# A change to a kernel

A Trainium2 kernel in Tile. Each change is traced through the code before it is run; then its result is given, and at the end why.

## The inputs

From the reference program:

~~~python
D_MODEL = 1024
BATCH = 1
SEQ = 512
DEPTH = 1
SSD_EXPAND = 2
D_SSD = SSD_EXPAND * D_MODEL
SSD_HEADDIM = 64
SSD_HEADS = D_SSD // SSD_HEADDIM
SSD_GROUPS = 8
SSD_STATE = 128
SSD_CONV = 4
SSD_CHUNK = 128
D_XBC = D_SSD + 2 * SSD_GROUPS * SSD_STATE
POOL_WINDOWS = (2, 4, 8, 16)
POOL_GROUPS = len(POOL_WINDOWS)
D_POOL = D_MODEL
POOL_GDIM = D_POOL // POOL_GROUPS
N_BRANCHES = 2
SPLIT_OFFSETS = (D_SSD, D_SSD + D_XBC, D_SSD + D_XBC + SSD_HEADS, D_SSD + D_XBC + SSD_HEADS + D_POOL)
D_IN_PROJ = D_SSD + D_XBC + SSD_HEADS + D_POOL + N_BRANCHES * D_MODEL
N_EXPERTS = 64
TOP_K = 8
N_EXPERT_GROUPS = 8
EXPERTS_PER_GROUP = N_EXPERTS // N_EXPERT_GROUPS
TOPK_GROUPS = 4
D_EXPERT = 256
D_SHARED = 256
ROUTED_SCALE = 2.5
MOE_BLOCK = 128
N_ADA = 6
EPS = 1e-6
kernel_name = 'hybrid_ssd_pool_moe_block'
~~~

The reference program's inputs, by name, type and shape:

~~~text
x: float32 [1, 512, 1024]
c: float32 [1, 1024]
w_ada: float32 [1, 1024, 6144]
b_ada: float32 [1, 6144]
norm_mix_g: float32 [1, 1024]
w_in: float32 [1, 1024, 9248]
conv_w: float32 [1, 4, 4096]
conv_b: float32 [1, 4096]
dt_bias: float32 [1, 32]
A_log: float32 [1, 32]
D_skip: float32 [1, 32]
ssd_norm_g: float32 [1, 2048]
pool_w: float32 [1, 4, 256, 256]
pool_scale: float32 [1, 1024]
w_br_ssd: float32 [1, 2048, 1024]
w_br_pool: float32 [1, 1024, 1024]
w_out: float32 [1, 1024, 1024]
norm_ffn_g: float32 [1, 1024]
w_router: float32 [1, 1024, 64]
router_bias: float32 [1, 64]
we_gate: float32 [1, 64, 1024, 256]
we_up: float32 [1, 64, 1024, 256]
we_down: float32 [1, 64, 256, 1024]
ws_gate: float32 [1, 1024, 256]
ws_up: float32 [1, 1024, 256]
ws_down: float32 [1, 256, 1024]
final_norm_g: float32 [1024]
~~~

## The kernel

This version passes the check below. Parts that the changes do not touch are left out, as marked.

~~~python
from contextlib import ExitStack
import numpy as np
import concourse.bass as bass
import concourse.bacc as bacc
import concourse.tile as tile
from concourse import mybir
from concourse.bass_utils import run_bass_kernel_spmd
from concourse.masks import make_identity
from concourse._compat import with_exitstack
F32 = mybir.dt.float32
F32R = mybir.dt.float32r
BF16 = mybir.dt.bfloat16
# ... lines 13 to 15 left out
AX = mybir.AxisListType
PSUM = bass.MemoryType.PSUM
DRAM = bass.MemoryType.DRAM
P = 128
T = 512
NT = 4
D = 1024
NK = 8
H = 32
G = 8
E = 64
EPS = 1e-6
OFF_Z, OFF_X, OFF_B, OFF_C, OFF_DT, OFF_XP, OFF_G = 0, 2048, 4096, 5120, 6144, 6176, 7200
WINDOWS = (2, 4, 8, 16)
class Ctx:
    pass
def split(k, raw, h, l):
    nc = k.nc
    nc.scalar.copy(h, raw)
    nc.vector.tensor_sub(l, raw, h.bitcast(F32))
def load_unit(k, pairs, n=2048):
    nc = k.nc
    raw = k.raw.tile([P, 2048], F32, name="raw", tag="raw")[:, :n]
    for view, src in pairs:
        nc.sync.dma_start(view(raw), src)
    h = k.hp.tile([P, 2048], F32R, name="wh", tag="wh")[:, :n]
    l = k.lp.tile([P, 2048], F32R, name="wl", tag="wl")[:, :n]
    split(k, raw, h, l)
    return h, l
def mm3(k, out, sh, sl, mh, ml, first, last):
    nc = k.nc
    nc.tensor.matmul(out, sh, mh, start=first, stop=False)
    nc.tensor.matmul(out, sh, ml, start=False, stop=False)
    nc.tensor.matmul(out, sl, mh, start=False, stop=last)
def rsqrt_mean(k, out, ss, n):
    nc = k.nc
    nc.gpsimd.tensor_scalar(out, ss, 1.0 / n, EPS, op0=ALU.mult, op1=ALU.add)
    nc.gpsimd.tensor_tensor(out, out, k.mhalf[:, :out.shape[1]], op=ALU.pow)
def constants(k):
    nc, cp, a = k.nc, k.const, k.a
    k.ident = cp.tile([P, P], F32, name="ident")
    make_identity(nc, k.ident)
# ... lines 58 to 62 left out
    nc.gpsimd.affine_select(k.triU, k.ones, pattern=[[1, P]], compare_op=ALU.is_ge, fill=0.0, base=0, channel_multiplier=-1)
    k.sufL = cp.tile([P, P], F32, name="sufL")
    nc.gpsimd.affine_select(k.sufL, k.ones, pattern=[[-1, P]], compare_op=ALU.is_gt, fill=0.0, base=0, channel_multiplier=1)
# ... lines 66 to 75 left out
    nc.gpsimd.iota(rec, pattern=[[1, 16]], base=1, channel_multiplier=0, allow_small_or_imprecise_dtypes=True)
    k.rec = cp.tile([P, 16], F32, name="recip")
    nc.vector.reciprocal(k.rec, rec)
    def rowb(src, n, name):
        t = cp.tile([P, n], F32, name=name)
        nc.gpsimd.dma_start(t, src.partition_broadcast(P))
        return t
    k.g1 = cp.tile([P, 8], F32, name="g1")
    with nc.allow_non_contiguous_dma(reason="small per-channel parameters"):
        nc.gpsimd.dma_start(k.g1, a.b_ada[0, 2048:3072].rearrange("(b p) -> p b", p=P))
    k.dtb = rowb(a.dt_bias[0], H, "dtb")
    k.negA = rowb(a.A_log[0], H, "negA")
    k.dsk = rowb(a.D_skip[0], H, "dsk")
def conv_params(k, pool, ps):
# ... lines 90 to 93 left out
    nc.tensor.transpose(t[:, :P], cwr, k.ident)
# ... lines 95 to 98 left out
    nc.tensor.transpose(t[:, :32], cbr, k.ident[:32, :32])
    nc.vector.tensor_copy(k.cb, t[:, :32])
def ada_acc(k, acc, u):
    nc = k.nc
    w = k.raw.tile([P, 2048], F32, name="raw", tag="raw")
    wv = w.rearrange("p (k f) -> p k f", k=NK)
    nc.sync.dma_start(wv, k.a.w_ada[0].rearrange("(p k) f -> p k f", k=NK)[:, :, u * 256:(u + 1) * 256])
    nc.vector.tensor_scalar(acc, wv[:, 0, :], k.cact[:, 0:1], None, op0=ALU.mult)
    for i in range(1, NK):
        nc.vector.scalar_tensor_tensor(acc, wv[:, i, :], k.cact[:, i:i + 1], acc, op0=ALU.mult, op1=ALU.add)
def ada_row(k, u):
# ... lines 110 to 112 left out
    if u < 12:
        ps = k.tr.tile([P, 512], F32, name="tr", tag="tr")
        for i in range(2):
            nc.tensor.matmul(ps[:, i:i + 1], acc[:, i * P:(i + 1) * P], k.ones[:, 0:1], start=True, stop=True)
        c = slice((u - 8) * 2, (u - 8) * 2 + 2)
        nc.vector.tensor_add(k.g1[:, c], ps[:, :2], k.g1[:, c])
# ... lines 119 to 121 left out
    ps = k.tr.tile([P, 512], F32, name="tr", tag="tr")
# ... lines 123 to 125 left out
    nc.gpsimd.dma_start(k.modrow[:, (u - 8) * 256:(u - 7) * 256], row)
def z_tile(k, t, h, l, zs, n):
    nc = k.nc
    ps = k.mm.tile([P, 512], F32, name="mm", tag="mm")
    ts_ = slice(t * P, (t + 1) * P)
    for kk in range(NK):
        mm3(k, ps[:, :n], k.uh[:, kk, ts_], k.ul[:, kk, ts_], h[:, kk, :], l[:, kk, :], kk == 0, kk == NK - 1)
# ... lines 133 to 135 left out
def prologue(k, pool):
# ... lines 137 to 146 left out
    for t in range(NT):
        x = pool.tile([P, D], F32, name="xin", bufs=4)
        nc.scalar.dma_start(x, a.x[0, t * P:(t + 1) * P, :])
        xs.append(x)
    constants(k)
    conv_params(k, pool, k.tr)
    ss = pool.tile([P, NT], F32, name="pss")
    inv = pool.tile([P, NT], F32, name="pinv")
    xT = pool.tile([P, NK, T], F32, name="xT")
    sq = pool.tile([P, D], F32, name="psq")
    for t in range(NT):
        nc.scalar.activation(sq, xs[t], AF.Square, accum_out=ss[:, t:t + 1])
        rsqrt_mean(k, inv[:, t:t + 1], ss[:, t:t + 1], D)
        nc.vector.tensor_scalar(xs[t], xs[t], inv[:, t:t + 1], None, op0=ALU.mult)
        xv = xs[t].rearrange("p (q k) -> p k q", k=NK)
        for hf in range(2):
            ps = k.tr.tile([P, 512], F32, name="tr", tag="tr")
            for q in range(4):
                nc.tensor.transpose(ps[:, q * P:(q + 1) * P], xv[:, hf * 4 + q, :], k.ident)
            nc.scalar.copy(xT[:, hf * 4:hf * 4 + 4, t * P:(t + 1) * P], ps.rearrange("p (q t) -> p q t", q=4))
# ... lines 167 to 171 left out
    for s in range(2):
        for kk in range(NK):
            nc.tensor.matmul(cols[:, s * NK + kk:s * NK + kk + 1], accv[:, s, kk, :], k.ones[:, 0:1], start=True, stop=True)
# ... lines 175 to 177 left out
    nc.vector.scalar_tensor_tensor(acol, mod[:, 8:16], 1.0, gcol, op0=ALU.add, op1=ALU.mult)
    for kk in range(NK):
        uf = pool.tile([P, T], F32, name="uf", bufs=2)
        nc.vector.tensor_scalar(uf, xT[:, kk, :], acol[:, kk:kk + 1], mod[:, kk:kk + 1], op0=ALU.mult, op1=ALU.add)
        split(k, uf, k.uh[:, kk, :], k.ul[:, kk, :])
# ... lines 183 to 188 left out
    split(k, z0, z0h, z0l)
    k.zs0 = k.zp.tile([P, NT, 256], F32, name="zs", tag="zs")
# ... lines 191 to 195 left out
    nc.vector.scalar_tensor_tensor(e, v, -1.0, v, op0=ALU.mult, op1=ALU.min)
    nc.scalar.activation(e, e, AF.Exp)
    w = pool.tile([P, n], F32, name="spw")
    nc.vector.tensor_scalar(w, e, 2.0, None, op0=ALU.add)
    nc.vector.reciprocal(w, w)
# ... lines 201 to 204 left out
    nc.vector.tensor_scalar(s, w2, 2.0 / 17, 2.0 / 15, op0=ALU.mult, op1=ALU.add)
    for d in (13, 11, 9, 7, 5, 3, 1):
        nc.vector.tensor_mul(s, s, w2)
        nc.vector.tensor_scalar(s, s, 2.0 / d, None, op0=ALU.add)
    nc.vector.tensor_mul(s, s, w)
    nc.vector.scalar_tensor_tensor(v, v, 0.0, s, op0=ALU.max, op1=ALU.add)
    nc.scalar.activation(k.negA, k.negA, AF.Exp)
    av = pool.tile([P, NT, H], F32, name="av")
    nc.vector.scalar_tensor_tensor(av, k.dt, -1.0, k.negA[:, None, :].to_broadcast([P, NT, H]), op0=ALU.mult, op1=ALU.mult)
# ... lines 214 to 217 left out
    ps = k.tr.tile([P, 512], F32, name="tr", tag="tr")
# ... lines 219 to 222 left out
def conv_block(k, ps, blk, out):
    nc = k.nc
    cv = k.wk.tile([P, T], F32, name="cv", bufs=2)
    nc.scalar.activation(cv, ps, AF.Identity, bias=k.cb[:, blk:blk + 1], scale=k.cw[:, 96 + blk:97 + blk])
    for sft in (1, 2, 3):
        j = 3 - sft
        nc.vector.scalar_tensor_tensor(cv[:, sft:], ps[:, :T - sft], k.cw[:, j * 32 + blk:j * 32 + blk + 1], cv[:, sft:],
                                       op0=ALU.mult, op1=ALU.add)
    nc.scalar.activation(out, cv, AF.Silu)
def project_T(k, wh, wl, sl):
    ps = k.mm.tile([P, 512], F32, name="mm", tag="mm")
    for kk in range(NK):
        mm3(k, ps, wh[:, kk, sl], wl[:, kk, sl], k.uh[:, kk, :], k.ul[:, kk, :], kk == 0, kk == NK - 1)
# ... lines 236 to 247 left out
def branch_out(k, wrows, yh, yl, acc, first):
    nc = k.nc
    vj = lambda t: t.rearrange("p (j d) -> p j d", j=2)
    wh, wl = load_unit(k, [(vj, wrows.rearrange("(p j) d -> p j d", j=2))])
    wh, wl = vj(wh), vj(wl)
    for db in range(8):
        ps = k.mm.tile([P, 512], F32, name="mm", tag="mm")
        for j in range(2):
            sl = slice(db * P, (db + 1) * P)
            mm3(k, ps, wh[:, j, sl], wl[:, j, sl], yh[:, j, :], yl[:, j, :], j == 0, j == 1)
        if first:
            nc.scalar.copy(acc[:, db, :], ps)
# ... lines 260 to 263 left out
def ssd_project(k, g, r):
    nc, wk = k.nc, k.wk
    xh, xl = w_in_unit(k, OFF_X + g * 256)
    bh, bl = w_in_unit2(k, OFF_B + g * 128, OFF_C + g * 128)
    r.xsT = wk.tile([P, 2, T], F32, name="xsT", bufs=2)
    for m in range(2):
        conv_block(k, project_T(k, xh, xl, slice(m * P, (m + 1) * P)), 2 * g + m, r.xsT[:, m, :])
# ... lines 271 to 273 left out
    conv_block(k, project_T(k, bh, bl, slice(0, P)), 16 + g, r.BT)
    yield
    conv_block(k, project_T(k, bh, bl, slice(P, 2 * P)), 24 + g, r.CT)
# ... lines 277 to 279 left out
    else:
        zh, zl = w_in_unit(k, OFF_Z + g * 256)
        r.zs = k.zp.tile([P, NT, 256], F32, name="zs", tag="zs")
# ... lines 283 to 286 left out
def ssd_scan(k, g, r):
    nc, wk = k.nc, k.wk
    h4 = slice(4 * g, 4 * g + 4)
# ... lines 290 to 293 left out
    for hf in range(2):
        ps = k.tr.tile([P, 512], F32, name="tr", tag="tr")
        for q in range(2):
            t = hf * 2 + q
            for m in range(2):
                nc.tensor.transpose(ps[:, q * 256 + m * P:q * 256 + (m + 1) * P], xsT[:, m, t * P:(t + 1) * P], k.ident)
        pv = ps.rearrange("p (t h d) -> p t h d", t=2, h=4)
        th = slice(hf * 2, hf * 2 + 2)
        nc.vector.tensor_mul(xdt[:, th], pv, k.dt[:, th, h4, None].to_broadcast([P, 2, 4, 64]))
        nc.scalar.copy(xsr[:, th], pv)
    nc.gpsimd.tensor_mul(xdec, xdt[:, 0:3], k.dec[:, 0:3, h4, None].to_broadcast([P, 3, 4, 64]))
    nc.gpsimd.tensor_mul(xsr, xsr, k.dsk[:, None, h4, None].to_broadcast([P, NT, 4, 64]))
    yield
    Bt = wk.tile([P, 3, P], F32, name="Bt")
    ps = k.tr.tile([P, 512], F32, name="tr", tag="tr")
    for c in range(3):
        nc.tensor.transpose(ps[:, c * P:(c + 1) * P], BT[:, c * P:(c + 1) * P], k.ident)
    nc.scalar.copy(Bt.rearrange("p c n -> p (c n)"), ps[:, :3 * P])
    cbm = wk.tile([P, NT, P], F32, name="cbm")
    ps = k.tr.tile([P, 512], F32, name="tr", tag="tr")
    for c in range(NT):
        nc.tensor.matmul(ps[:, c * P:(c + 1) * P], BT[:, c * P:(c + 1) * P], CT[:, c * P:(c + 1) * P], start=True, stop=True)
    nc.vector.tensor_mul(cbm, ps.rearrange("p (c l) -> p c l", c=NT), k.triU[:, None, :].to_broadcast([P, NT, P]))
    yield
    Lts = []
    tri = k.triU[:, None, :].to_broadcast([P, 4, P])
    def decay(c):
        mh = wk.tile([P, 4, P], F32R, name="movh", bufs=1)
        ml = wk.tile([P, 4, P], F32R, name="movl", bufs=1)
        nc.vector.tensor_mul(mh, tri, k.ah[:, c, h4, None].to_broadcast([P, 4, P]))
        nc.vector.tensor_mul(ml, tri, k.al[:, c, h4, None].to_broadcast([P, 4, P]))
        ps = k.sd.tile([P, 512], F32, name="sd", tag="sd")
# ... lines 326 to 329 left out
        nc.vector.tensor_mul(Lt, Lt, cbm[:, c, None, :].to_broadcast([P, 4, P]))
        Lts.append(Lt)
    prev = [None] * NT
    def state(c):
# ... lines 334 to 339 left out
        else:
            nc.vector.tensor_mul(pr, prev[c], k.cdec[:, c, h4, None].to_broadcast([P, 4, 64]))
# ... lines 342 to 344 left out
    ss = wk.tile([P, NT], F32, name="yss", bufs=2)
    inv = wk.tile([P, NT], F32, name="yinv", bufs=2)
    def out(c):
# ... lines 348 to 355 left out
        if c > 0:
            yo = wk.tile([P, 4, 64], F32, name="yo", bufs=2)
            nc.vector.tensor_mul(yo, ydv[:, 1], k.ecs[:, c, h4, None].to_broadcast([P, 4, 64]))
            nc.vector.tensor_add(y[:, c], y[:, c], yo)
        yc = y[:, c].rearrange("p h d -> p (h d)")
        nc.vector.tensor_mul(yc, yc, zs[:, c, :])
        sq = wk.tile([P, 256], F32, name="ysq", tag="xpad")
        nc.scalar.activation(sq, yc, AF.Square, accum_out=ss[:, c:c + 1])
# ... lines 364 to 380 left out
    rsqrt_mean(k, inv, ss, 256)
    for c in range(NT):
        yc = y[:, c].rearrange("p h d -> p (h d)")
        nc.vector.tensor_scalar(yc, yc, inv[:, c:c + 1], None, op0=ALU.mult)
# ... lines 385 to 388 left out
    for j in range(2):
        ps = k.tr.tile([P, 512], F32, name="tr", tag="tr")
        for c in range(NT):
            nc.tensor.transpose(ps[:, c * P:(c + 1) * P], yv[:, c, j, :], k.ident)
        gcol = k.ng[:, 2 * g + j:2 * g + j + 1]
        nc.scalar.activation(r.yh[:, j, :], ps, AF.Copy, scale=gcol)
        nc.vector.scalar_tensor_tensor(r.yl[:, j, :], ps, gcol, r.yh[:, j, :].bitcast(F32), op0=ALU.mult, op1=ALU.subtract)
def pool_group(k, gi):
    nc, a, wk = k.nc, k.a, k.wk
    w = WINDOWS[gi]
    xh, xl = w_in_unit(k, OFF_XP + gi * 256)
    ph = wk.tile([P, 2, T], F32R, name="plh")
    pl = wk.tile([P, 2, T], F32R, name="pll")
    for m in range(2):
        ps = project_T(k, xh, xl, slice(m * P, (m + 1) * P))
        xp = wk.tile([P, 16 + T], F32, name="xpad")
        nc.gpsimd.memset(xp[:, :16], 0.0)
        nc.scalar.copy(xp[:, 16:], ps)
        s = wk.tile([P, 16 + T], F32, name="pls", tag="cv", bufs=2)
        s2 = wk.tile([P, 16 + T], F32, name="pls2", tag="cv", bufs=2)
        cur, step, lo = xp, 1, 0
        for dst in (s, s2, s, s2)[:gi + 1]:
            lo += step
            nc.vector.tensor_add(dst[:, lo:], cur[:, lo:], cur[:, lo - step:16 + T - step])
            cur, step = dst, step * 2
        nc.vector.tensor_mul(cur[:, 16:16 + w - 1], cur[:, 16:16 + w - 1], k.rec[:, :w - 1])
        nc.vector.tensor_scalar(cur[:, 15 + w:], cur[:, 15 + w:], 1.0 / w, None, op0=ALU.mult)
        nc.vector.tensor_sub(cur[:, 16:], cur[:, 16:], xp[:, 16:])
        split(k, cur[:, 16:], ph[:, m, :], pl[:, m, :])
        yield
    vm = lambda t: t.rearrange("p (m d) -> p m d", m=2)
    wh, wl = load_unit(k, [(vm, a.pool_w[0, gi].rearrange("(m p) d -> p m d", p=P))], 512)
    whv = wh.rearrange("p (m q j) -> p m j q", m=2, j=2)
    wlv = wl.rearrange("p (m q j) -> p m j q", m=2, j=2)
    yh = wk.tile([P, 2, T], F32R, name="pTh")
    yl = wk.tile([P, 2, T], F32R, name="pTl")
    yield
    for j in range(2):
        ps = k.mm.tile([P, 512], F32, name="mm", tag="mm")
        for m in range(2):
            mm3(k, ps, whv[:, m, j, :], wlv[:, m, j, :], ph[:, m, :], pl[:, m, :], m == 0, m == 1)
        scol = k.psc[:, 2 * gi + j:2 * gi + j + 1]
        nc.scalar.activation(yh[:, j, :], ps, AF.Copy, scale=scol)
        nc.vector.scalar_tensor_tensor(yl[:, j, :], ps, scol, yh[:, j, :].bitcast(F32), op0=ALU.mult, op1=ALU.subtract)
    yield
    yield from branch_out(k, a.w_br_pool[0, gi * 256:(gi + 1) * 256, :], yh, yl, k.yp, gi == 0)
def weave(dense, thin, ratio):
    dense, n = iter(dense), 0
    for _ in dense:
        n += 1
        if n >= ratio:
            n -= ratio
            next(thin, None)
    for _ in thin:
        pass
def mixer(k):
    a = k.a
    rs = [Ctx() for _ in range(G)]
    def dense(g):
        if g + 1 < G:
            yield from ssd_project(k, g + 1, rs[g + 1])
        if g > 0:
            yield from branch_out(k, a.w_br_ssd[0, (g - 1) * 256:g * 256, :], rs[g - 1].yh, rs[g - 1].yl, k.ys, g == 1)
        ada_row(k, 8 + 2 * g)
        ada_row(k, 9 + 2 * g)
        if g % 2 == 1:
            yield from pool_group(k, g // 2)
    for _ in ssd_project(k, 0, rs[0]):
        pass
    for g in range(G):
        weave(dense(g), ssd_scan(k, g, rs[g]), 1)
    for _ in branch_out(k, a.w_br_ssd[0, 7 * 256:, :], rs[7].yh, rs[7].yl, k.ys, False):
        pass
def merge(k, mg):
    nc = k.nc
    mh = mg.tile([P, NK, T], F32R, name="mh")
    ml = mg.tile([P, NK, T], F32R, name="ml")
    for i in range(4):
        sh, sl = w_in_unit(k, OFF_G + i * 256)
        qh, ql = w_in_unit(k, OFF_G + D + i * 256)
        for m in range(2):
            db = 2 * i + m
            gs = mg.tile([P, T], F32, name="gs", bufs=2)
            gp = mg.tile([P, T], F32, name="gp", bufs=2)
            nc.scalar.activation(gs, project_T(k, sh, sl, slice(m * P, (m + 1) * P)), AF.Sigmoid)
            nc.scalar.activation(gp, project_T(k, qh, ql, slice(m * P, (m + 1) * P)), AF.Sigmoid)
            nc.vector.tensor_mul(gs, gs, k.ys[:, db, :])
            nc.vector.tensor_mul(gp, gp, k.yp[:, db, :])
            nc.vector.tensor_add(gs, gs, gp)
            split(k, gs, mh[:, db, :], ml[:, db, :])
    return mh, ml
def mix_out(k, mg, mh, ml):
    nc, a = k.nc, k.a
    nc.gpsimd.dma_start(k.hs, a.x[0].rearrange("(t p) d -> p t d", p=P))
    wv = a.w_out[0].rearrange("(j p) f -> p j f", p=P)
    v3 = lambda t: t.rearrange("p (j f) -> p j f", j=NK)
    for i in range(4):
        wh, wl = load_unit(k, [(v3, wv[:, :, i * 256:(i + 1) * 256])])
        wh, wl = v3(wh), v3(wl)
        for m in range(2):
            db = 2 * i + m
            ps = k.mm.tile([P, 512], F32, name="mm", tag="mm")
            sl = slice(m * P, (m + 1) * P)
            for j in range(NK):
                mm3(k, ps, wh[:, j, sl], wl[:, j, sl], mh[:, j, :], ml[:, j, :], j == 0, j == NK - 1)
            mx = mg.tile([P, T], F32, name="mx", tag="gs", bufs=2)
            nc.scalar.activation(mx, ps, AF.Copy, scale=k.g1[:, db:db + 1])
            pt = k.tr.tile([P, 512], F32, name="tr", tag="tr")
            for t in range(NT):
                nc.tensor.transpose(pt[:, t * P:(t + 1) * P], mx[:, t * P:(t + 1) * P], k.ident)
            hv = k.hs[:, :, db * P:(db + 1) * P]
            nc.vector.tensor_add(hv, hv, pt.rearrange("p (t d) -> p t d", t=NT))
def rowb(k, pool, src, name):
# ... lines 502 to 546 stand in the diff
        nc.vector.max(top[:, i, :], chg[:, i, :])
    gs = rp.tile([P, NT, 8], F32, name="gsc")
    nc.vector.tensor_add(gs.rearrange("p t g -> p (t g)"), top[:, :, 0], top[:, :, 1])
    low = rp.tile([P, 8, 8], F32, name="low")
    nc.gpsimd.memset(low, 1.0)
    nc.gpsimd.affine_select(low, low, pattern=[[1, 8], [-1, 8]], compare_op=ALU.is_gt, fill=0.0, base=0, channel_multiplier=0)
    gt = rp.tile([P, NT, 8, 8], F32, name="gt")
    eq = rp.tile([P, NT, 8, 8], F32, name="eq")
    other = gs[:, :, None, :].to_broadcast([P, NT, 8, 8])
    mine = gs[:, :, :, None].to_broadcast([P, NT, 8, 8])
    nc.vector.tensor_tensor(gt, other, mine, op=ALU.is_gt)
    nc.vector.tensor_tensor(eq, other, mine, op=ALU.is_equal)
    nc.vector.tensor_mul(eq, eq, low[:, None, :, :].to_broadcast([P, NT, 8, 8]))
    nc.vector.tensor_add(gt, gt, eq)
    rank = rp.tile([P, NT * 8], F32, name="rank")
    nc.vector.tensor_reduce(rank, gt.rearrange("p t g j -> p (t g) j"), axis=AX.X, op=ALU.add)
    gm = rp.tile([P, NT * 8], F32, name="gm")
    nc.vector.tensor_scalar(gm, rank, 4.0, None, op0=ALU.is_lt)
    pen = rp.tile([P, NT * 8], F32, name="pen")
    nc.vector.tensor_scalar(pen, gm, -1.0, 3.0e38, op0=ALU.add, op1=ALU.mult)
    nc.vector.tensor_mul(chg, chg, gm[:, :, None].to_broadcast([P, NT * 8, 8]))
    nc.vector.tensor_add(chg, chg, pen[:, :, None].to_broadcast([P, NT * 8, 8]))
    rep = rp.tile([P, NT, E], F32, name="rep")
    best = rp.tile([P, NT, 8], F32, name="best")
    for t in range(NT):
        nc.vector.max(best[:, t, :], ch[:, t, :])
        nc.vector.match_replace(rep[:, t, :], best[:, t, :], ch[:, t, :], -3.3e38)
    sel = rp.tile([P, NT, E], F32, name="sel")
    nc.vector.tensor_tensor(sel, rep, ch, op=ALU.is_lt)
    selb = rp.tile([P, NT, E], BF16, name="selb")
    nc.vector.tensor_copy(selb, sel)
    pos = k.ix.tile([P, NT + 1, E], F32, name="pos", tag="ix")
    onesb = rp.tile([P, P], BF16, name="onesb")
    nc.vector.memset(onesb, 1.0)
    befb = rp.tile([P, P], BF16, name="befb")
    nc.vector.tensor_sub(befb, k.triU, k.ident)
    for t in range(NT):
        for q in range(t):
            nc.tensor.matmul(pos[:, t, :], onesb, selb[:, q, :], start=q == 0, stop=False)
        nc.tensor.matmul(pos[:, t, :], befb, selb[:, t, :], start=t == 0, stop=True)
    for q in range(NT):
        nc.tensor.matmul(pos[:, NT, :], onesb, selb[:, q, :], start=q == 0, stop=q == NT - 1)
    k.posm = mp.tile([P, NT, E], F32, name="posm")
    nc.vector.scalar_tensor_tensor(k.posm, pos[:, 0:NT, :], 1.0, sel, op0=ALU.add, op1=ALU.mult)
    nc.vector.tensor_scalar(k.posm, k.posm, -1.0, None, op0=ALU.add)
    cnt = rp.tile([P, E], F32, name="cnt")
    nc.vector.tensor_copy(cnt, pos[:, NT, :])
    k.over = mp.tile([P, E], I32, name="over")
    nc.vector.tensor_scalar(k.over, cnt, float(P), None, op0=ALU.is_gt)
    cm = rp.tile([P, 1], F32, name="cm")
# ... lines 597 to 609 stand in the diff
    while step < E:
# ... lines 611 to 632 stand in the diff
        k.nc.vector.tensor_scalar(oh[:, t], k.iota[:, :nb, :], pm[:, t:t + 1], None, op0=ALU.is_equal)
    return oh
def slot_rows(k, oh, vv, nb):
    nc, wp = k.nc, k.wp
    ps = k.ix.tile([P, nb, 4], F32, name="ixp", tag="ix")
    for b in range(nb):
        for t in range(NT):
            nc.tensor.matmul(ps[:, b, 0:3], oh[:, t, b, :], vv[:, t, :], start=t == 0, stop=t == NT - 1)
    fx = wp.tile([P, 4, nb], F32, name="fx", bufs=2)
    nc.vector.tensor_copy(fx[:, 0:3, :], ps[:, :, 0:3].rearrange("p b c -> p c b"))
    idx = wp.tile([P, 2, nb], I32, name="idx", bufs=6)
    nc.vector.scalar_tensor_tensor(fx[:, 3, :], fx[:, 0, :], 4096.0, fx[:, 1, :], op0=ALU.add, op1=ALU.add)
    nc.vector.tensor_copy(idx[:, 0, :], fx[:, 3, :])
    nc.vector.scalar_tensor_tensor(idx[:, 1, :], fx[:, 3, :], 8.0, fx[:, 2, :], op0=ALU.mult, op1=ALU.add)
    return idx
def gather(k, idx, b, xg):
# ... lines 649 to 726 stand in the diff
    nc = k.nc
    y = k.wp.tile([P, D], F32, name="yout", bufs=2)
    for n in range(2):
        nc.scalar.copy(y[:, n * 512:(n + 1) * 512], ps[n])
# ... lines 731 to 759 stand in the diff
            dn[e] = load_down(k, a.we_down[0, e])
    def onehot(e):
        if e < E:
            oh[e] = slot_onehot(k, k.posm[:, :, e], 2)
    def index(e):
        if e < E:
            idx[e] = slot_rows(k, oh.pop(e), k.V[:, :, e, :], 2)
    def fetch(e):
# ... lines 768 to 808 stand in the diff
    with tc.If(r):
        with nc.allow_non_contiguous_dma(reason="positions by expert, in the rare case"):
            for t in range(NT):
                nc.gpsimd.dma_start(k.pmd[:, :, t].rearrange("e p -> p e"), k.posm[:, t, :])
                nc.gpsimd.dma_start(k.pmd[:, :, NT + t].rearrange("e p -> p e"), k.kk[:, t, :])
        with tc.For_i(0, E, 1) as e:
            es = bass.ds(e, 1)
# ... lines 816 to 822 stand in the diff
            nc.vector.tensor_copy(vv[:, :, 0:2], k.V[:, :, 0, 0:2])
            nc.vector.tensor_copy(vv[:, :, 2], pk[:, NT:])
            for b in (2, 3):
                pm = k.wp.tile([P, NT], F32, name="pmb", bufs=2)
                nc.vector.tensor_scalar(pm, pk[:, :NT], -128.0 * b, None, op0=ALU.add)
                idx = slot_rows(k, slot_onehot(k, pm, 1), vv, 1)
                whole_block(k, gather(k, idx, 0, k.xg[3]), idx, 0, gu, dn)
def finish(k, fp, out):
    nc, a = k.nc, k.a
    g2 = rowb(k, fp, k.modrow[0, 3 * D:4 * D], "g2f")
    gf = rowb(k, fp, a.final_norm_g, "gfin")
    ss = fp.tile([P, NT], F32, name="oss")
    inv = fp.tile([P, NT], F32, name="oinv")
    for t in range(NT):
        yv = k.Y[t * 1024:(t + 1) * 1024, :].rearrange("(p q) d -> p q d", q=8)
        acc = fp.tile([P, D], F32, name="oacc", bufs=2)
        for hf in range(4):
            yt = fp.tile([P, 2, D], F32, name="yin", bufs=5)
            nc.sync.dma_start(yt, yv[:, hf * 2:hf * 2 + 2, :])
            for q in range(2):
                w = k.w8[:, t, hf * 2 + q:hf * 2 + q + 1]
                if hf == 0 and q == 0:
                    nc.vector.tensor_scalar(acc, yt[:, q, :], w, None, op0=ALU.mult)
                else:
                    nc.vector.scalar_tensor_tensor(acc, yt[:, q, :], w, acc, op0=ALU.mult, op1=ALU.add)
        nc.vector.tensor_mul(acc, acc, g2)
        nc.vector.tensor_add(acc, acc, k.hs[:, t, :])
        o = fp.tile([P, D], F32, name="oo", bufs=2)
        nc.scalar.activation(o, acc, AF.Square, accum_out=ss[:, t:t + 1])
        rsqrt_mean(k, inv[:, t:t + 1], ss[:, t:t + 1], D)
        nc.vector.scalar_tensor_tensor(o, acc, inv[:, t:t + 1], gf, op0=ALU.mult, op1=ALU.mult)
        nc.scalar.dma_start(out[0, t * P:(t + 1) * P, :], o)
@with_exitstack
def block_kernel(ctx, tc, a, out):
    nc = tc.nc
    k = Ctx()
    k.nc, k.tc, k.a = nc, tc, a
    ent = ctx.enter_context
    dram = ent(tc.tile_pool(name="dram", bufs=1, space=DRAM))
    k.modrow = dram.tile([1, 4096], F32, name="modrow")
    k.u2d = dram.tile([T, D], F32, name="u2d")
    k.Y = dram.tile([8 * T, D], F32, name="Y")
    k.pmd = dram.tile([E, P, 2 * NT], F32, name="pmd")
    k.const = ent(tc.tile_pool(name="const", bufs=1))
    k.raw = ent(tc.tile_pool(name="raw", bufs=2))
    k.hp = ent(tc.tile_pool(name="hp", bufs=2))
    k.lp = ent(tc.tile_pool(name="lp", bufs=2))
    with ExitStack() as p1:
        k.mm = p1.enter_context(tc.tile_pool(name="mm", bufs=3, space=PSUM))
        k.tr = p1.enter_context(tc.tile_pool(name="tr", bufs=2, space=PSUM))
        k.sd = p1.enter_context(tc.tile_pool(name="sd", bufs=3, space=PSUM))
        for n in ("dt", "ah", "al", "ecs", "dec", "cdec"):
            setattr(k, n, k.const.tile([P, NT, H], F32, name="c_" + n))
# ... lines 876 to 894 stand in the diff
    k.gu = ent(tc.tile_pool(name="gu", bufs=2, space=PSUM))
# ... lines 896 to 927 stand in the diff
def kernel(**inputs):
    nc = bacc.Bacc("TRN2", target_bir_lowering=False, num_devices=1)
    a, arrays = Ctx(), {}
    for name, value in inputs.items():
        value = np.asarray(value)
        t = nc.dram_tensor(f"in_{name}_dram", value.shape, mybir.dt.from_np(value.dtype), kind="ExternalInput")
        setattr(a, name, t.ap())
        arrays[f"in_{name}_dram"] = value
    out = nc.dram_tensor("out_0_dram", inputs["x"].shape, F32, kind="ExternalOutput").ap()
    with tile.TileContext(nc) as tc:
        block_kernel(tc, a, out)
    nc.finalize()
    return run_bass_kernel_spmd(nc, [arrays], core_ids=[0]).results[0]["out_0_dram"]
~~~

## The check

Each version is built for the chip and then run in the instruction-level simulator with its race detector on. The run must end, and the outputs must be finite and agree with the reference within bounds. A version can fail by a data race, a semaphore race, a deadlock, NaN or inf, wrong values, a read of memory that it has not written, or a refusal by the build. The simulator fills memory that was never written with NaN and refuses most reads of bytes that still belong to an earlier tile. Tile gives a tile its slot at its first write; tiles of one tag take their slots in the order in which the code first writes them, while other ready work may be reordered; a deadlock over slots is found when the kernel is built.

## Change 1, to the kernel above

~~~diff
--- before.py
+++ after.py
@@ -502,45 +502,43 @@
     t = pool.tile([P, D], F32, name=name)
     k.nc.gpsimd.dma_start(t, src.partition_broadcast(P))
     return t
+def ffn_rows(k, fp, tmp):
+    nc, a = k.nc, k.a
+    k.sh2 = rowb(k, fp, k.modrow[0, D:2 * D], "sh2")
+    k.a2 = rowb(k, fp, k.modrow[0, 2 * D:3 * D], "a2")
+    gf = rowb(k, tmp, a.norm_ffn_g[0], "gf")
+    nc.vector.scalar_tensor_tensor(k.a2, k.a2, 1.0, gf, op0=ALU.add, op1=ALU.mult)
+    k.g2 = rowb(k, fp, k.modrow[0, 3 * D:4 * D], "g2s")
+    k.wr = fp.tile([P, NK, E], F32, name="wr")
+    nc.gpsimd.dma_start(k.wr, a.w_router[0].rearrange("(p k) e -> p k e", k=NK))
+    k.rb = fp.tile([P, E], F32, name="rb")
+    nc.gpsimd.dma_start(k.rb, a.router_bias[0].partition_broadcast(P))
 def ffn_norm(k, sp):
-    nc, a = k.nc, k.a
-    sh2 = rowb(k, sp, k.modrow[0, D:2 * D], "sh2")
-    a2 = rowb(k, sp, k.modrow[0, 2 * D:3 * D], "a2")
-    gf = rowb(k, sp, a.norm_ffn_g[0], "gf")
-    nc.vector.scalar_tensor_tensor(a2, a2, 1.0, gf, op0=ALU.add, op1=ALU.mult)
-    wr = sp.tile([P, NK, E], F32, name="wr")
-    nc.gpsimd.dma_start(wr, a.w_router[0].rearrange("(p k) e -> p k e", k=NK))
+    nc = k.nc
     ss = sp.tile([P, NT], F32, name="fss")
     inv = sp.tile([P, NT], F32, name="finv")
     lg = k.ix.tile([P, NT, E], F32, name="lg", tag="ix")
     for t in range(NT):
-        ht = k.hs[:, t, :]
+        sq = sp.tile([P, D], F32, name="fsq", tag="uf2")
+        nc.scalar.activation(sq, k.hs[:, t, :], AF.Square, accum_out=ss[:, t:t + 1])
+    rsqrt_mean(k, inv, ss, D)
+    for t in range(NT):
         u2 = sp.tile([P, D], F32, name="u2", bufs=2)
-        nc.scalar.activation(u2, ht, AF.Square, accum_out=ss[:, t:t + 1])
-        rsqrt_mean(k, inv[:, t:t + 1], ss[:, t:t + 1], D)
-        nc.vector.scalar_tensor_tensor(u2, ht, inv[:, t:t + 1], a2, op0=ALU.mult, op1=ALU.mult)
-        nc.vector.tensor_add(u2, u2, sh2)
+        nc.vector.scalar_tensor_tensor(u2, k.hs[:, t, :], inv[:, t:t + 1], k.a2, op0=ALU.mult, op1=ALU.mult)
+        nc.vector.tensor_add(u2, u2, k.sh2)
         nc.sync.dma_start(k.u2d[t * P:(t + 1) * P, :], u2)
-        uv = u2.rearrange("p (q k) -> p k q", k=NK)
-        uf = sp.tile([P, NK, P], F32, name="uf2", bufs=2)
-        for hf in range(2):
-            ps = k.xt.tile([P, 512], F32, name="xt", tag="xt")
-            for q in range(4):
-                nc.tensor.transpose(ps[:, q * P:(q + 1) * P], uv[:, hf * 4 + q, :], k.ident)
-            ks = slice(hf * 4, hf * 4 + 4)
-            nc.scalar.copy(uf[:, ks, :], ps.rearrange("p (q t) -> p q t", q=4))
-            split(k, uf[:, ks, :], k.u2h[:, ks, t * P:(t + 1) * P], k.u2l[:, ks, t * P:(t + 1) * P])
+        uf = sp.tile([P, NK, P], F32, name="uf2")
+        ts_ = slice(t * P, (t + 1) * P)
+        turn(k, u2, (k.u2h[:, :, ts_], k.u2l[:, :, ts_]), uf)
         for kk in range(NK):
-            nc.tensor.matmul(lg[:, t, :], uf[:, kk, :], wr[:, kk, :], start=kk == 0, stop=kk == NK - 1)
+            nc.tensor.matmul(lg[:, t, :], uf[:, kk, :], k.wr[:, kk, :], start=kk == 0, stop=kk == NK - 1)
     return lg
 def route(k, rp, lg):
     nc, a, mp = k.nc, k.a, k.keep
-    rb = rp.tile([P, E], F32, name="rb")
-    nc.gpsimd.dma_start(rb, a.router_bias[0].partition_broadcast(P))
     sc = rp.tile([P, NT, E], F32, name="sc")
     nc.scalar.activation(sc, lg, AF.Sigmoid)
     ch = rp.tile([P, NT, E], F32, name="ch")
-    nc.vector.tensor_add(ch, sc, rb[:, None, :].to_broadcast([P, NT, E]))
+    nc.vector.tensor_add(ch, sc, k.rb[:, None, :].to_broadcast([P, NT, E]))
     top = rp.tile([P, NT * 8, 8], F32, name="top")
     chg = ch.rearrange("p t (g j) -> p (t g) j", j=8)
     for i in range(NT * 8):
@@ -597,13 +595,6 @@
     nc.vector.tensor_reduce(cm, cnt, axis=AX.X, op=ALU.max)
     k.rare = mp.tile([P, 1], I32, name="rare")
     nc.vector.tensor_scalar(k.rare, cm, 2.0 * P, None, op0=ALU.is_gt)
-    w = rp.tile([P, NT, E], F32, name="wts")
-    nc.vector.tensor_mul(w, sc, sel)
-    ws = rp.tile([P, NT], F32, name="wsum")
-    nc.vector.tensor_reduce(ws, w, axis=AX.X, op=ALU.add)
-    nc.vector.reciprocal(ws, ws)
-    nc.vector.tensor_mul(w, w, ws[:, :, None].to_broadcast([P, NT, E]))
-    nc.vector.tensor_scalar(w, w, 2.5, None, op0=ALU.mult)
     ka = rp.tile([P, NT, E], F32, name="ka")
     kb = rp.tile([P, NT, E], F32, name="kb")
     cur, nxt, step = sel, ka, 1
@@ -611,22 +602,29 @@
         nc.vector.tensor_copy(nxt[:, :, :step], cur[:, :, :step])
         nc.vector.tensor_add(nxt[:, :, step:], cur[:, :, step:], cur[:, :, :E - step])
         cur, nxt, step = nxt, (kb if nxt is ka else ka), step * 2
-    kk = nxt
-    nc.vector.tensor_sub(kk, cur, sel)
-    k.w8 = mp.tile([P, NT, 8], F32, name="w8")
-    for q in range(8):
-        tmp = rp.tile([P, NT, E], F32, name="w8t", bufs=2)
-        nc.vector.scalar_tensor_tensor(tmp, kk, float(q), w, op0=ALU.is_equal, op1=ALU.mult)
-        nc.vector.tensor_reduce(k.w8[:, :, q], tmp, axis=AX.X, op=ALU.add)
+    k.kk = mp.tile([P, NT, E], F32, name="kkeep")
+    nc.vector.tensor_sub(k.kk, cur, sel)
     pc = rp.tile([P, 1], F32, name="pc")
     nc.gpsimd.iota(pc, pattern=[[0, 1]], base=0, channel_multiplier=1, allow_small_or_imprecise_dtypes=True)
     k.V = mp.tile([P, NT, E, 3], BF16, name="V")
     nc.vector.tensor_copy(k.V[:, :, :, 0], pc[:, :, None].to_broadcast([P, NT, E]))
     for t in range(NT):
         nc.gpsimd.memset(k.V[:, t, :, 1], float(128 * t - 4096))
-    nc.vector.tensor_copy(k.V[:, :, :, 2], kk)
-    k.kk = mp.tile([P, NT, E], F32, name="kkeep")
-    nc.gpsimd.tensor_copy(k.kk, kk)
+    nc.vector.tensor_copy(k.V[:, :, :, 2], k.kk)
+    k.w8 = mp.tile([P, NT, 8], F32, name="w8")
+    def weights():
+        w = k.wn = mp.tile([P, NT, E], F32, name="wts")
+        nc.vector.tensor_mul(w, sc, sel)
+        ws = rp.tile([P, NT], F32, name="wsum")
+        nc.vector.tensor_reduce(ws, w, axis=AX.X, op=ALU.add)
+        nc.vector.reciprocal(ws, ws)
+        nc.vector.tensor_mul(w, w, ws[:, :, None].to_broadcast([P, NT, E]))
+        nc.vector.tensor_scalar(w, w, 2.5, None, op0=ALU.mult)
+    return weights
+def weight_of(k, q):
+    tmp = k.wp.tile([P, NT, E], F32, name="w8t")
+    k.nc.vector.scalar_tensor_tensor(tmp, k.kk, float(q), k.wn, op0=ALU.is_equal, op1=ALU.mult)
+    k.nc.vector.tensor_reduce(k.w8[:, :, q], tmp, axis=AX.X, op=ALU.add)
 def slot_onehot(k, pm, nb):
     oh = k.wp.tile([P, NT, nb, P], BF16, name="oh", bufs=2)
     for t in range(NT):
@@ -649,78 +647,80 @@
     k.nc.gpsimd.indirect_dma_start(out=xg, out_offset=None, in_=k.u2d, bounds_check=T - 1, oob_is_err=False,
                                    in_offset=bass.IndirectOffsetOnAxis(ap=idx[:, 0, b:b + 1], axis=0))
     return xg
-def turn(k, xg):
-    nc = k.nc
-    xv = xg.rearrange("p (q k) -> p k q", k=NK)
-    xh = k.wp.tile([P, NK, P], F32R, name="xh", bufs=2)
-    xl = k.wp.tile([P, NK, P], F32R, name="xl", bufs=2)
+def turn(k, src, x, full=None):
+    nc = k.nc
+    xv = src.rearrange("p (q k) -> p k q", k=NK)
     for hf in range(2):
         ps = k.xt.tile([P, 512], F32, name="xt", tag="xt")
         for q in range(4):
             nc.tensor.transpose(ps[:, q * P:(q + 1) * P], xv[:, hf * 4 + q, :], k.ident)
         ks = slice(hf * 4, hf * 4 + 4)
         pv = ps.rearrange("p (q t) -> p q t", q=4)
-        nc.scalar.copy(xh[:, ks, :], pv)
-        nc.vector.tensor_sub(xl[:, ks, :], pv, xh[:, ks, :].bitcast(F32))
-    return xh, xl
-def unit_alloc(k):
-    raws, hs, ls = k.rings
-    n = k.nu
-    k.nu += 1
-    return (raws[n % len(raws)].tile([P, 2048], F32, name="raw", tag="raw"),
-            hs[n % len(hs)].tile([P, 2048], F32R, name="wh", tag="wh"),
-            ls[n % len(ls)].tile([P, 2048], F32R, name="wl", tag="wl"))
+        if full is not None:
+            nc.scalar.copy(full[:, ks, :], pv)
+        nc.scalar.copy(x[0][:, ks, :], pv)
+        nc.vector.tensor_sub(x[1][:, ks, :], pv, x[0][:, ks, :].bitcast(F32))
+    return x
+class Unit:
+    def __init__(self, k):
+        ring = k.rings[0]
+        self.raw = ring[k.nu % len(ring)].tile([P, 2048], F32, name="raw", tag="raw")
+        k.nu += 1
+    def split(self, k):
+        hs, ls = k.rings[1:]
+        self.h = hs[k.ns % len(hs)].tile([P, 2048], F32R, name="wh", tag="wh")
+        self.l = ls[k.ns % len(ls)].tile([P, 2048], F32R, name="wl", tag="wl")
+        k.ns += 1
+        split(k, self.raw, self.h, self.l)
 def load_gu(k, gate, up):
     gv, uv = (w.rearrange("(p k) f -> p k f", k=NK) for w in (gate, up))
     units = []
     for hf in range(2):
-        raw, h, l = unit_alloc(k)
-        rv = raw.rearrange("p (k s f) -> p k s f", k=4, s=2)
+        unit = Unit(k)
+        rv = unit.raw.rearrange("p (k s f) -> p k s f", k=4, s=2)
         k.nc.sync.dma_start(rv[:, :, 0, :], gv[:, hf * 4:hf * 4 + 4, :])
         k.nc.sync.dma_start(rv[:, :, 1, :], uv[:, hf * 4:hf * 4 + 4, :])
-        units.append((raw, h, l))
+        units.append(unit)
     return units
 def load_down(k, down):
-    raw, h, l = unit_alloc(k)
-    k.nc.sync.dma_start(raw.rearrange("p (j d) -> p j d", j=2), down.rearrange("(p j) d -> p j d", j=2))
-    return raw, h, l
-def gate_up_mm(k, x, units):
+    unit = Unit(k)
+    k.nc.sync.dma_start(unit.raw.rearrange("p (j d) -> p j d", j=2), down.rearrange("(p j) d -> p j d", j=2))
+    return unit
+def gate_up_mm(k, x, units, ps=None, halves=(0, 1)):
     xh, xl = x
-    ps = k.gu.tile([P, 512], F32, name="gu", tag="gu")
-    for kk in range(NK):
-        _, h, l = units[kk // 4]
-        sl = slice((kk % 4) * 512, (kk % 4) * 512 + 512)
-        mm3(k, ps, xh[:, kk, :], xl[:, kk, :], h[:, sl], l[:, sl], kk == 0, kk == NK - 1)
+    if ps is None:
+        ps = k.gu.tile([P, 512], F32, name="gu", tag="gu")
+    for hf in halves:
+        h, l = units[hf].h, units[hf].l
+        for q in range(4):
+            kk = hf * 4 + q
+            sl = slice(q * 512, q * 512 + 512)
+            mm3(k, ps, xh[:, kk, :], xl[:, kk, :], h[:, sl], l[:, sl], kk == 0, kk == NK - 1)
     return ps
 def gate_act(k, ps):
     nc = k.nc
-    hid = k.wp.tile([P, 256], F32, name="hid", bufs=2)
+    hid = k.wp.tile([P, 256], F32, name="hid", bufs=3)
     nc.scalar.activation(hid, ps[:, :256], AF.Silu)
     nc.vector.tensor_mul(hid, hid, ps[:, 256:])
     return hid
-def gate_up(k, x, units):
-    return gate_act(k, gate_up_mm(k, x, units))
-def down_in(k, hid):
+def down_in(k, hid, hx):
     nc = k.nc
     hv = hid.rearrange("p (q j) -> p j q", j=2)
-    ps = k.ht.tile([P, 256], F32, name="ht", tag="ht")
+    ps = k.ht.tile([P, 2, P], F32, name="ht", tag="ht")
     for j in range(2):
-        nc.tensor.transpose(ps[:, j * P:(j + 1) * P], hv[:, j, :], k.ident)
-    hh = k.wp.tile([P, 256], F32R, name="hh", bufs=2)
-    hl = k.wp.tile([P, 256], F32R, name="hl", bufs=2)
-    nc.scalar.copy(hh, ps)
-    nc.vector.tensor_sub(hl, ps, hh.bitcast(F32))
-    return hh, hl
+        nc.tensor.transpose(ps[:, j, :], hv[:, j, :], k.ident)
+    nc.scalar.copy(hx[0], ps)
+    nc.vector.tensor_sub(hx[1], ps, hx[0].bitcast(F32))
+    return hx
 def down(k, hx, unit):
     hh, hl = hx
-    _, wh, wl = unit
+    wh, wl = unit.h, unit.l
     out = []
     for n in range(2):
         ps = k.yo.tile([P, 512], F32, name="yo", tag="yo")
         for j in range(2):
             sl = slice(j * D + n * 512, j * D + n * 512 + 512)
-            js = slice(j * P, (j + 1) * P)
-            mm3(k, ps, hh[:, js], hl[:, js], wh[:, sl], wl[:, sl], j == 0, j == 1)
+            mm3(k, ps, hh[:, j, :], hl[:, j, :], wh[:, sl], wl[:, sl], j == 0, j == 1)
         out.append(ps)
     return out
 def scatter(k, idx, b, ps):
@@ -731,29 +731,34 @@
     nc.gpsimd.indirect_dma_start(out=k.Y, out_offset=bass.IndirectOffsetOnAxis(ap=idx[:, 1, b:b + 1], axis=0), in_=y, in_offset=None,
                                  bounds_check=8 * T - 1, oob_is_err=False)
 def whole_block(k, xg, idx, b, gu, dn):
-    hid = gate_up(k, turn(k, xg), gu)
-    scatter(k, idx, b, down(k, down_in(k, hid), dn))
-def shared_expert(k, sp):
-    nc, a = k.nc, k.a
-    gu = load_gu(k, a.ws_gate[0], a.ws_up[0])
-    dn = load_down(k, a.ws_down[0])
-    for u in gu + [dn]:
-        split(k, *u)
-    g2 = rowb(k, sp, k.modrow[0, 3 * D:4 * D], "g2s")
-    for t in range(NT):
-        ts_ = slice(t * P, (t + 1) * P)
-        hid = gate_up(k, (k.u2h[:, :, ts_], k.u2l[:, :, ts_]), gu)
-        ps = down(k, down_in(k, hid), dn)
+    hid = gate_act(k, gate_up_mm(k, turn(k, xg, k.xT[0]), gu))
+    scatter(k, idx, b, down(k, down_in(k, hid, k.hx[0]), dn))
+def shared_expert(k, sp, gu, dn):
+    nc = k.nc
+    x = [tuple(u[:, :, t * P:(t + 1) * P] for u in (k.u2h, k.u2l)) for t in range(NT)]
+    ps = [(k.gu if t < 2 else k.yo).tile([P, 512], F32, name="gus", tag="gu" if t < 2 else "yo") for t in range(NT)]
+    for t in range(NT):
+        gate_up_mm(k, x[t], gu, ps[t], (0,))
+    dn.split(k)
+    hx = [tuple(u[:, 0:2, t * P:(t + 1) * P] for u in (k.u2h, k.u2l)) for t in range(NT)]
+    for t in range(NT):
+        gate_up_mm(k, x[t], gu, ps[t], (1,))
+        if t > 0:
+            down_in(k, hid, hx[t - 1])
+        hid = gate_act(k, ps[t])
+    down_in(k, hid, hx[NT - 1])
+    for t in range(NT):
+        po = down(k, hx[t], dn)
         for n in range(2):
             tmp = sp.tile([P, 512], F32, name="shy", bufs=2)
             ns = slice(n * 512, (n + 1) * 512)
-            nc.vector.tensor_mul(tmp, ps[n], g2[:, ns])
-            nc.vector.tensor_add(k.hs[:, t, ns], k.hs[:, t, ns], tmp)
-def experts(k):
+            nc.vector.tensor_mul(tmp, po[n], k.g2[:, ns])
+            nc.gpsimd.tensor_add(k.hs[:, t, ns], k.hs[:, t, ns], tmp)
+def experts(k, weights, shared):
     nc, tc, a = k.nc, k.tc, k.a
     ET = mybir.EngineType
     mine = (ET.PE, ET.Activation, ET.DVE, ET.Pool)
-    idx, xg, xT, gu, dn, oh = {}, {}, {}, {}, {}, {}
+    idx, xg, gu, dn, oh = {}, {}, {}, {}, {}
     def load(e):
         if e < E:
             gu[e] = load_gu(k, a.we_gate[0, e], a.we_up[0, e])
@@ -768,41 +773,56 @@
         if e < E:
             xg[e] = gather(k, idx[e], 0, k.xg[e % 3])
     load(0)
-    load(1)
     for e in range(3):
         onehot(e)
         index(e)
-    onehot(3)
     fetch(0)
     fetch(1)
+    weights()
+    shared()
+    onehot(3)
     for u in gu[0]:
-        split(k, *u)
-    xT[0] = turn(k, xg[0])
+        u.split(k)
+    load(1)
+    turn(k, xg[0], k.xT[0])
     with tc.manual_schedule():
-        hx = None
+        def last_down(e):
+            if e > 0:
+                scatter(k, idx[e - 1], 0, down(k, k.hx[(e - 1) % 2], dn[e - 1]))
         for e in range(E):
+            xT, xnext = k.xT[e % 2], k.xT[(e + 1) % 2]
+            hx, hlast = k.hx[e % 2], k.hx[(e + 1) % 2]
             fetch(e + 2)
             r = nc.values_load(k.over[0:1, e:e + 1], min_val=0, max_val=1, engines=mine)
             with tc.If(r):
                 gather(k, idx[e], 1, k.xg[3])
-            hid_ps = gate_up_mm(k, xT[e], gu[e])
-            split(k, *dn[e])
+            gps = gate_up_mm(k, xT, gu[e])
+            dn[e].split(k)
             if e + 1 < E:
-                split(k, *gu[e + 1][0])
-            hid = gate_act(k, hid_ps)
+                gu[e + 1][0].split(k)
+            hid = gate_act(k, gps)
             if e + 1 < E:
-                xT[e + 1] = turn(k, xg[e + 1])
+                gu[e + 1][1].split(k)
+            load(e + 2)
+            with tc.If(r) as branch:
+                turn(k, k.xg[3], xT)
+                last_down(e)
+                down_in(k, hid, hx)
+                g1 = gate_up_mm(k, xT, gu[e])
+                if e + 1 < E:
+                    turn(k, xg[e + 1], xnext)
+                down_in(k, gate_act(k, g1), hlast)
+                scatter(k, idx[e], 1, down(k, hlast, dn[e]))
+            with branch.Else():
+                if e + 1 < E:
+                    turn(k, xg[e + 1], xnext)
+                last_down(e)
+                down_in(k, hid, hx)
             index(e + 3)
-            if e > 0:
-                scatter(k, idx[e - 1], 0, down(k, hx, dn[e - 1]))
-            hx = down_in(k, hid)
-            if e + 1 < E:
-                split(k, *gu[e + 1][1])
             onehot(e + 4)
-            load(e + 2)
-            with tc.If(r):
-                whole_block(k, k.xg[3], idx[e], 1, gu[e], dn[e])
-        scatter(k, idx[E - 1], 0, down(k, hx, dn[E - 1]))
+            if 8 <= e < 16:
+                weight_of(k, e - 8)
+        last_down(E)
 def rare_blocks(k):
     nc, tc, a = k.nc, k.tc, k.a
     r = nc.values_load(k.rare[0:1, 0:1], min_val=0, max_val=1)
@@ -816,7 +836,7 @@
             gu = load_gu(k, a.we_gate[0, es].rearrange("o d f -> (o d) f"), a.we_up[0, es].rearrange("o d f -> (o d) f"))
             dn = load_down(k, a.we_down[0, es].rearrange("o d f -> (o d) f"))
             for u in gu + [dn]:
-                split(k, *u)
+                u.split(k)
             pk = k.wp.tile([P, 2 * NT], F32, name="pk")
             nc.sync.dma_start(pk, k.pmd[es].rearrange("o p t -> (o p) t"))
             vv = k.wp.tile([P, NT, 3], BF16, name="vv")
@@ -876,19 +896,23 @@
         up = p1.enter_context(tc.tile_pool(name="up", bufs=1))
         k.uh = up.tile([P, NK, T], F32R, name="uh")
         k.ul = up.tile([P, NK, T], F32R, name="ul")
-        k.zp = p1.enter_context(tc.tile_pool(name="zp", bufs=2))
+        k.wkstack = ExitStack()
+        k.zp = k.wkstack.enter_context(tc.tile_pool(name="zp", bufs=2, side="right"))
         with tc.tile_pool(name="pro", bufs=1) as pro:
             prologue(k, pro)
         accp = p1.enter_context(tc.tile_pool(name="accp", bufs=1))
         k.ys = accp.tile([P, NK, T], F32, name="ys")
         k.yp = accp.tile([P, NK, T], F32, name="yp")
-        k.wkstack = ExitStack()
         k.wk = k.wkstack.enter_context(tc.tile_pool(name="wk", bufs=1))
         mixer(k)
         k.wkstack.close()
         hsp = ent(tc.tile_pool(name="hsp", bufs=1, side="right"))
         k.hs = hsp.tile([P, NT, D], F32, name="hs")
+        k.keep = ent(tc.tile_pool(name="keep", bufs=1, side="right"))
+        fr = ExitStack()
+        frp = fr.enter_context(tc.tile_pool(name="frp", bufs=1, side="right"))
         with tc.tile_pool(name="mg", bufs=1) as mg:
+            ffn_rows(k, frp, mg)
             mh, ml = merge(k, mg)
             mix_out(k, mg, mh, ml)
     k.xt = ent(tc.tile_pool(name="xt", bufs=2, space=PSUM))
@@ -896,32 +920,42 @@
     k.ht = ent(tc.tile_pool(name="ht", bufs=1, space=PSUM))
     k.yo = ent(tc.tile_pool(name="yo", bufs=2, space=PSUM))
     k.ix = ent(tc.tile_pool(name="ix", bufs=1, space=PSUM))
-    k.rings = ([k.raw], [k.hp], [k.lp])
-    k.nu = 0
-    k.wp = ent(tc.tile_pool(name="wp", bufs=1))
-    k.keep = keep = ent(tc.tile_pool(name="keep", bufs=1, side="right"))
-    iot = keep.tile([P, 2, P], F32, name="iotaf")
-    nc.gpsimd.iota(iot, pattern=[[P, 2], [1, P]], base=0, channel_multiplier=0, allow_small_or_imprecise_dtypes=True)
-    k.iota = keep.tile([P, 2, P], BF16, name="iota")
-    nc.vector.tensor_copy(k.iota, iot)
-    k.xg = [keep.tile([P, D], F32, name=f"xg{i}") for i in range(4)]
-    for t in k.xg:
-        nc.gpsimd.memset(t, 0.0)
-    with tc.tile_pool(name="sp", bufs=1) as sp:
+    with ExitStack() as p2:
+        raw2 = p2.enter_context(tc.tile_pool(name="raw2", bufs=2))
+        k.wp = p2.enter_context(tc.tile_pool(name="wp", bufs=1))
+        k.rings = ([k.raw, k.raw, raw2, raw2], [k.hp], [k.lp])
+        k.nu = k.ns = 0
+        iot = k.wp.tile([P, 2, P], F32, name="iotaf")
+        nc.gpsimd.iota(iot, pattern=[[P, 2], [1, P]], base=0, channel_multiplier=0, allow_small_or_imprecise_dtypes=True)
+        k.iota = k.keep.tile([P, 2, P], BF16, name="iota")
+        nc.vector.tensor_copy(k.iota, iot)
+        k.xg = [k.wp.tile([P, D], F32, name=f"xg{i}") for i in range(4)]
+        for t in k.xg:
+            nc.gpsimd.memset(t, 0.0)
+        k.xT = [tuple(k.wp.tile([P, NK, P], F32R, name=f"x{n}{i}") for n in "hl") for i in range(2)]
+        k.hx = [tuple(k.wp.tile([P, 2, P], F32R, name=f"h{n}{i}") for n in "hl") for i in range(2)]
+        spx = ExitStack()
+        sp = spx.enter_context(tc.tile_pool(name="sp", bufs=1))
         k.u2h = sp.tile([P, NK, T], F32R, name="u2h")
         k.u2l = sp.tile([P, NK, T], F32R, name="u2l")
+        sgu = load_gu(k, a.ws_gate[0], a.ws_up[0])
+        sdn = load_down(k, a.ws_down[0])
+        for u in sgu:
+            u.split(k)
         with tc.tile_pool(name="fnp", bufs=1) as fnp:
             lg = ffn_norm(k, fnp)
-        with tc.tile_pool(name="rp", bufs=1) as rp:
-            route(k, rp, lg)
-            shared_expert(k, rp)
-    with ExitStack() as p2:
-        raw2 = p2.enter_context(tc.tile_pool(name="raw2", bufs=2))
-        hp2 = p2.enter_context(tc.tile_pool(name="hp2", bufs=3))
-        lp2 = p2.enter_context(tc.tile_pool(name="lp2", bufs=3))
-        k.rings = ([k.raw, k.raw, raw2, raw2], [k.hp] * 2 + [hp2] * 3, [k.lp] * 2 + [lp2] * 3)
-        k.nu = 0
-        experts(k)
+        rp = spx.enter_context(tc.tile_pool(name="rp", bufs=1))
+        weights = route(k, rp, lg)
+        def shared():
+            shared_expert(k, rp, sgu, sdn)
+            spx.close()
+            fr.close()
+            hp2 = p2.enter_context(tc.tile_pool(name="hp2", bufs=3))
+            lp2 = p2.enter_context(tc.tile_pool(name="lp2", bufs=3))
+            k.ns = 0
+            k.rings[1][:] = [hp2] * 3 + [k.hp] * 2
+            k.rings[2][:] = [lp2] * 3 + [k.lp] * 2
+        experts(k, weights, shared)
         rare_blocks(k)
     with tc.tile_pool(name="fp", bufs=1) as fp:
         finish(k, fp, out)
~~~

### Trace

1. Hunks in order, contents only.
   - `ffn_rows`: new SBUF rows `k.sh2`, `k.a2`, `k.g2`, `k.wr`, `k.rb` in pool `frp`, with `gf` in `mg`.
   - `ffn_norm`: all squares first, tag `uf2` shared by `fsq` and `uf`, then `turn` into `u2h/u2l`.
   - `route`: `k.kk` goes directly into `keep`; weights are deferred to a closure; `weight_of` fills `w8` later.
   - `turn`, `Unit`: raw slots counted by `k.nu`, split slots by `k.ns`; `wh`/`wl` are taken at `split`.
   - `gate_up_mm`, `down_in`: optional PSUM tile and halves, caller-supplied `hx`.
   - `shared_expert`: four PSUM tiles from tags `gu` and `yo`; `hx` aliases `u2h/u2l[:, 0:2]`.
   - `experts`: split, load, turn and down are reordered, with an If/Else around the tail.
   - `block_kernel`: `zp` to the right side, `keep`/`frp` earlier, `wp` before `sp`, `hp2`/`lp2` opened inside `shared`.

2. `ffn_norm`. `fsq` is [128,1024] F32 and `uf` is [128,8,128] F32, 4096 bytes each, in one slot. Each `fsq` is dead after its activation. `ss` gets all four columns before `rsqrt_mean(k, inv, ss, D)`, and `k.mhalf[:, :out.shape[1]]` must be at least 4 wide; `rsqrt_mean(k, inv, ss, 256)` in the scan already uses that width. `k.wr`, `k.rb`, `k.a2` and `k.sh2` are all written in `ffn_rows` first.

3. Does `down_in` overwrite inputs that are still needed? For t=1 it writes `u2h[:, 0:2, 0:128]`. Those columns fed `gate_up_mm(k, x[0], gu, ps[0], (0,))`, issued before; half 1 reads kk 4 to 7. Tile orders that write after the tracked read, and the new readers are the later `down(k, hx[t], dn)`.

4. PSUM. Pools hold xt 2, gu 2, ht 1, yo 2, ix 1: eight banks. `shared_expert` holds two `gu` and two `yo` tiles, all consumed by `gate_act` before `down` requests `yo`. One group per bank is open at a time, interleaved over different banks, so a start on one bank does not clear another's bits. `nc.gpsimd.tensor_add(k.hs..., tmp)` has only SBUF operands, while the PSUM read stays on `nc.vector.tensor_mul(tmp, po[n], ...)`. That respects the Trainium skill's PSUM page, which denies GpSimd any PSUM access.

5. Raw slots, ring `[raw, raw, raw2, raw2]`. n=0,1 are shared gate/up in raw; n=2 is shared down in raw2 slot 0. `load(0)`: n=3 raw2 slot 1, n=4 raw slot 0, n=5 raw slot 1; both sgu splits precede it. `load(1)`: n=6 raw2 slot 0 after `dn.split(k)`; n=7 raw2 slot 1 and n=8 raw slot 0 after `for u in gu[0]: u.split(k)`. At e=0 `load(2)`: n=9 replaces n=5 (`dn[0]`), split; n=10, 11 replace `gu[1]`, both split. Each earlier raw tile's last reader precedes the load.

6. Split slots during the shared expert: ring `[k.hp]` of two. `sgu[0]`, `sgu[1]` take both. `dn.split(k)` wants the slot of `sgu[0]`, whose last readers are the four half-0 passes directly before it. It is free.

7. Split slots in the expert loop. `k.ns = 0` and the ring is `[hp2] * 3 + [k.hp] * 2`, with `hp2` at bufs=3 and `hp` at 2: five slots for tag `wh`, and five for `wl`. By hand:
   - before the loop: `gu[0][0]` → hp2 slot 0, `gu[0][1]` → hp2 slot 1.
   - e=0: `dn[0].split` → ns=2, hp2 slot 2; `gu[1][0]` → ns=3, hp; `gu[1][1]` → ns=4, hp. Both hp slots were freed by the shared expert. `last_down(0)` does nothing, so `dn[0]` has not been read.
   - e=1: `gate_up_mm(k, xT, gu[1])`; `dn[1].split` → ns=5, hp2 slot 0, freed by `gu[0][0]`; `gu[2][0]` → ns=6, hp2 slot 1, freed by `gu[0][1]`; `gu[2][1]` → ns=7, 7 % 5 = 2, hp2 again.

8. Is hp2 slot 2 free at ns=7? It holds `dn[0].h`. The readers of `dn[0]` are the rare-branch `down(k, hlast, dn[0])` in e=0 and `down(k, k.hx[0], dn[0])` inside `last_down(1)`. The latter stands in both arms of the e=1 `tc.If(r) as branch`, after `gu[e + 1][1].split(k)` and `load(e + 2)`. The other hp2 slots hold `dn[1]` and `gu[2][0]`, just written, with readers later still.

9. Could reordering free it? Everything here is under `tc.manual_schedule()`, where the loop is written as the intended order. Even counted over all five slots, `gu[1][0]` and `gu[1][1]` are still needed by `g1 = gate_up_mm(k, xT, gu[e])` in the If, alongside `dn[0]`, `dn[1]` and `gu[2][0]`; `gu[2][1]` is a sixth live unit. The first write of `gu[2][1]` waits on the release of `dn[0]`, and that reader comes later on the same engines. ScalarE's `split` copy stands ahead of the ScalarE work in that If block (the `turn` copies), and `last_down` feeds ScalarE's output copy too. Neither side can go first.

10. Did the earlier order have this problem? There, `scatter(k, idx[e - 1], 0, down(k, hx, dn[e - 1]))` stood before `split(k, *gu[e + 1][1])`, so five slots sufficed and `dn[e - 1]` had been read. The move of the split ahead of the If removes that, with no added slot.

11. Space. At `rp` the sizable parts are raw/hp/lp/raw2 64 KiB, `wp` about 53, `sp` 32, `rp` about 15, `hs` 16, `keep` about 5, `frp` about 14.5: roughly 200 KiB plus `const`. Several constants are in left-out lines, so the total cannot be formed in bytes. It is near the roughly 208 KiB limit and stays a secondary risk.

12. Remaining places. `idx` bufs=6 covers e-1 through e+3. `hid` bufs=3 covers the If's extra one. In the If, `last_down(e)` reads `hlast` before `down_in(k, gate_act(k, g1), hlast)` writes it. `w8` is filled in e=8 to 15, before `finish`.

13. Ranking. The slot cycle at e=1 follows from program order under `tc.manual_schedule()` and recurs for every e up to 62; no branch value avoids it. A refusal for space is only possible. The forecast is a deadlock over `wh`/`wl` slots, found when the kernel is built: `gu[2][1].split` waits for `dn[0]`, which `last_down(1)` reads only afterwards.

Verdict before the run: it deadlocks (chance of passing: 6 in 100).

### Result

The version deadlocked.

~~~text
DeadlockException: Deadlock detected!
Tile wh_7009 (needed by I-7011, InstTensorCopy from kernel.py::34) is waiting for a slot of tag 'wh' (without tag= or offset=, a tile's tag is its name) of pool 'hp2' (bufs=3); all of that tag's slots are held by wh_6804, wh_6998, wh_7002.
Tile raw_7019 (needed by I-7020, InstDMACopy from kernel.py::687) is waiting for a slot of tag 'raw' (without tag= or offset=, a tile's tag is its name) of pool 'raw2' (bufs=2); all of that tag's slots are held by raw_6822, raw_6825.
If the tiles on a line above must be live at the same time, raise bufs= for their tag or give some of them another tag.
  line 971, in kernel: with tile.TileContext(nc) as tc:
~~~

## Trying a fix

Steps 7 and 8 found it: wh_7009 is gu[2][1].h, and the three hp2 holders are dn[0], dn[1] and gu[2][0]. raw_7019 only follows, since raw_6822 awaits that split. Split and load must both follow the branch; this keeps its arms.

~~~diff
--- before.py
+++ after.py
@@ -802,7 +802,4 @@
                 gu[e + 1][0].split(k)
             hid = gate_act(k, gps)
-            if e + 1 < E:
-                gu[e + 1][1].split(k)
-            load(e + 2)
             with tc.If(r) as branch:
                 turn(k, k.xg[3], xT)
@@ -819,4 +816,7 @@
                 last_down(e)
                 down_in(k, hid, hx)
+            if e + 1 < E:
+                gu[e + 1][1].split(k)
+            load(e + 2)
             index(e + 3)
             onehot(e + 4)
~~~

Split e+1's second half now takes the slot of dn[e-1] after either arm has read it, so five wh and five wl slots suffice. The three raw tiles of load(e + 2) replace dn[e] and both halves of gu[e+1], all split by then. The remaining risk is a fault that the deadlock hid, such as the aliasing in the shared expert. It looks sound by step 3, so passing is more likely than not. Chance of passing: 72 in 100.

The patched version passed the check.

The run confirms that moving the split and the load behind the branch clears the deadlock; no chip ran it. The patch cures the fault and keeps both arms. It gives up the chance to issue that split and the load ahead of the branch. "Split and load must both follow the branch" is too strong: both may stay before it if `last_down(e)` is moved ahead of them.

## Why change 1 failed

The rule that decides, from the build message and the code: a slot is reused only after the last reader of the tile that holds it, so when all of the tag's slots are held, and the readers that would free them stand behind the new tile's first write and the schedule cannot bring any of them ahead of it, that closes a cycle. Before the change, the `scatter` that held `down(k, hx, dn[e - 1])` stood ahead of `split(k, *gu[e + 1][1])`, and that order protected the five slots.

On a chip. The build stops while the instructions are being ordered, so no program exists and nothing reaches a chip.

The trace in hindsight. The forecast was right, by the real cause. Steps 7 and 8 decided it: the hand count of `k.ns` and the place of `last_down`.

False: step 9, "that reader comes later on the same engines". The reader is `down`, TensorE matmuls, while `gu[2][1].split(k)` issues `nc.scalar.copy` and `nc.vector.tensor_sub`. What fixes the order is the code's sequence: the split stands before the If that holds the read. Whether `tc.manual_schedule()` or the If, which is scheduled as one unit, keeps the read there, the message does not say.

Also false: step 7, "`dn[0]` has not been read". The rare arm of e=0 holds `down(k, hlast, dn[0])`, as step 8 says. The count stands, since `last_down(1)` still has to read `dn[0]`.

Step 5's raw order holds as written; the raw2 wait follows from the stuck split.

Step 11's space doubt is settled: the patched version leaves the pools and tile sizes alone, and it builds. Step 12's accesses in the rare branch stand in the patched version too, which passed; the result does not show whether the inputs took that arm.

To carry over. When a change moves a tile's first write, a last reader or an If in a loop over a shared slot ring, run the slot counter by hand until the ring has wrapped. Check that the tile evicted at each first write has its last reader earlier in the code, or that the schedule is free to bring that reader ahead.
